# A change to a kernel

A Trainium2 kernel in Tile. Each change is traced through the code before it is run; then its result is given, and at the end why.

## The inputs

From the reference program:

~~~python
D_MODEL = 1024
BATCH = 1
SEQ = 256
DEPTH = 2
GRID_W = 64
CTX_LEN = 256
HEAD_DIM = 64
MIX_WIDTH = D_MODEL
A_HEADS = MIX_WIDTH // (2 * HEAD_DIM)
A_WIDTH = A_HEADS * HEAD_DIM
DECAY_LORA = 64
ICLR_LORA = 64
GATE_LORA = 128
B_HEADS = MIX_WIDTH // (2 * HEAD_DIM)
B_KV_HEADS = 2
WINDOW = 128
BLOCK = 128
C_HEADS = MIX_WIDTH // (2 * HEAD_DIM)
NA_KH = 8
NA_KW = 16
NA_QC = 16
NA_KC = 32
D_HEADS = MIX_WIDTH // (2 * HEAD_DIM)
D_KV_HEADS = 2
D_FF = 4 * D_MODEL
ROPE_BASE = 10000.0
NORM_EPS = 1e-6
GN_EPS = 64e-5
NEG_INF = -1e30
ATTN_SCALE = HEAD_DIM ** -0.5
N_EVEN = (DEPTH + 1) // 2
N_ODD = DEPTH // 2
A_IN = 3 * A_WIDTH + 2 * DECAY_LORA + 2 * ICLR_LORA + GATE_LORA
B_IN = (B_HEADS + 2 * B_KV_HEADS) * HEAD_DIM
C_IN = 3 * C_HEADS * HEAD_DIM
D_IN = (D_HEADS + 2 * D_KV_HEADS) * HEAD_DIM
EVEN_IN = A_IN + B_IN
ODD_IN = C_IN + D_IN
DEPTH_2 = 1
NSA_HEADS = 8
NSA_KV_GROUPS = 2
NSA_GROUP = NSA_HEADS // NSA_KV_GROUPS
NSA_HEAD_DIM = 64
ROPE_THETA = 500000.0
def setup_inputs(seed=0):
    out = dict(first_inputs(seed))
    for name, value in second_inputs(seed + 1).items():
        if name != "x":
            out[name + "_2"] = value
    return out
def setup_inputs(seed=0):
    import zlib
    import numpy as np
    out = dict(_drawn_inputs(seed))
    spreads = {}
    factors = {'a_w2': 8.0,
     'a_a0': 4.377,
     'a_gn_w': 3.195,
     'a_gn_b': 6.48,
     'b_sink': 8.0,
     'd_q_gain': 8.0,
     'd_k_gain': 8.0,
     'norm_mix_w_2': 4.207,
     'cmp_pe_k_2': 64.0,
     'cmp_pe_v_2': 64.0,
     'ret_gn_w_2': 8.0,
     'norm_ffn_w_2': 13.117,
     'ffn_conv_b_2': 26.881,
     'norm_final_w_2': 7.788,
     'c_rpb': 3.006}
    for name, (base, spread) in spreads.items():
        noise = np.random.default_rng([zlib.crc32(name.encode()), seed]).standard_normal(out[name].shape)
        drawn = base * np.exp(spread * noise) if base else spread * noise
        out[name] = jnp.asarray(drawn.astype(out[name].dtype))
    for name, factor in factors.items():
        out[name] = (out[name] * factor).astype(out[name].dtype)
    return out
~~~

## The kernel

This version passes the check below. Parts that the changes do not touch are left out, as marked.

~~~python
import math
from contextlib import ExitStack
import numpy as np
import concourse.bass as bass
import concourse.tile as tile
from concourse import mybir
from concourse._compat import with_exitstack
F32 = mybir.dt.float32
F32R = mybir.dt.float32r
AF = mybir.ActivationFunctionType
OP = mybir.AluOpType
AX = mybir.AxisListType
# ... lines 13 to 49 left out
    on = (d < 16)[:, None]
# ... lines 51 to 102 left out
_COFF, _CSIZE = {}, {}
# ... lines 104 to 123 left out
def body(ctx: ExitStack, tc: tile.TileContext, A, out, dbg=None):
    nc = tc.nc
    V, S, G, T = nc.vector, nc.scalar, nc.gpsimd, nc.tensor
    R = lambda ap: ap.bitcast(F32)
    cp = ctx.enter_context(tc.tile_pool(name="cp", bufs=1))
    sm = ctx.enter_context(tc.tile_pool(name="sm", bufs=4))
    psp = ctx.enter_context(tc.tile_pool(name="psp", bufs=1, space=PSUM))
# ... lines 131 to 137 left out
    B_D = ring(0, 1)
    B_S, B_P, B_O = ring(2, 3, 4), ring(5, 6), ring(7)
    B_N, B_A = ring(6, 7), ring(7)
# ... lines 141 to 145 left out
    def load_const(g, pool):
        t_ = pool.tile([128, _CSIZE[g]], F32, name="cst_" + g)
# ... lines 148 to 155 left out
    def vec(n, i=0, k=None):
        o, w = _PV[n]
        return pv[:, o + i:o + (w if k is None else i + k)]
# ... lines 159 to 162 left out
        G.tensor_scalar(r, x, scale, eps, op0=OP.mult, op1=OP.add)
# ... lines 164 to 167 left out
    def wraw(W, r0, kt, c0, n, name="raw"):
        t_ = hl[0].tile([128, 1024], F32, name=name, tag="raw", bufs=hl[1])
        v_ = t_[:, :kt * n].rearrange("p (k c) -> p k c", k=kt)
# ... lines 171 to 173 left out
        raw, _ = wraw(W, r0, kt, c0, n)
        hi = hl[0].tile([128, 1024], F32R, name="whi", tag="whi")
# ... lines 176 to 189 left out
        T.matmul(p_, wh, xh, start=first, stop=False)
        T.matmul(p_, wh, xl, start=False, stop=False)
        T.matmul(p_, wl, xh, start=False, stop=last)
    def mmX(p_, xh, xl, wh, wl, first, last):
        T.matmul(p_, xh, wh, start=first, stop=False)
        T.matmul(p_, xh, wl, start=False, stop=False)
        T.matmul(p_, xl, wh, start=False, stop=last)
    def gemm_T(W, cols, xh, xl, evac, halves=0, toks=(0, 512), kt=8):
# ... lines 198 to 200 left out
        while i < len(cols):
# ... lines 202 to 208 left out
            pts = [(B_H if grp < halves else B_D)("psT") for _ in take]
# ... lines 210 to 225 left out
        V.tensor_tensor(dst_l, src, R(dst_h), op=OP.subtract)
# ... lines 227 to 231 left out
        S.activation(th, vec(n), AF.Tanh, scale=0.5)
        t2 = sm.tile([128, 8], F32, name="sth2", tag="sth2", bufs=1)
        V.scalar_tensor_tensor(t2, th, 1.0, vec(n), op0=OP.add, op1=OP.mult)
        V.tensor_scalar(sT[:, :, i], t2, 0.5, None, op0=OP.mult)
    def ada_chunk(l, j, pool=None, bank=None):
        p_ = (bank or B_A)("psA")
# ... lines 238 to 250 left out
        q_ = (bank or B_A)("psA2")
# ... lines 252 to 259 left out
    def gain_vec(gname, l, part, who, name, o=0, n=8):
        t_ = cp.tile([128, n], F32, name=name)
        V.scalar_tensor_tensor(t_, adaT[l][:, 8 * part + o:8 * part + o + n, who], 1.0, vec(gname, 8 * l + o, n),
                               op0=OP.add, op1=OP.mult)
        return t_
    def bcast_rows(pool, tvec, name, tag, scale=1.0):
        o = pool.tile([128, 1024], F32, name=name, tag=tag)
        for h in range(2):
            p_ = B_N("psB")
# ... lines 269 to 271 left out
            S.activation(o[:, h * 512:(h + 1) * 512], p_, AF.Copy, scale=scale)
        return o
    def gain_rows(pool, gname, l, part, who, name, tag):
        t_ = sm.tile([128, 8], F32, name="gt_" + name, tag="gt", bufs=2)
        V.scalar_tensor_tensor(t_, adaT[l][:, 8 * part:8 * part + 8, who], 1.0, vec(gname, 8 * l, 8), op0=OP.add,
                               op1=OP.mult)
        return bcast_rows(pool, t_, "gr_" + name, tag)
    def gate_rows(pool, l, part, gname, who, name, tag):
        t_ = sm.tile([128, 8], F32, name="gt_" + name, tag="gt", bufs=2)
        V.tensor_tensor(t_, adaT[l][:, 8 * part:8 * part + 8, who], vec(gname, 8 * l, 8), op=OP.mult)
        return bcast_rows(pool, t_, "gr_" + name, tag, 32.0)
    def shift_rows(l, part, who, name):
        t_ = sm.tile([128, 8], F32, name="st_" + name, tag="gt", bufs=2)
        V.tensor_copy(t_, adaT[l][:, 8 * part:8 * part + 8, who])
        p_ = B_N("psSh")
        T.transpose(p_[0:8, 0:128], t_, ident)
# ... lines 288 to 290 left out
    def rstd_of(pieces, name):
        ss = sm.tile([128, 2], F32, name="ss" + name, tag="ss")
        for i, ap in enumerate(pieces):
# ... lines 294 to 300 left out
    HS = (slice(0, 512), slice(512, 1024))
    def diag_of(r, name):
        d = sm.tile([128, 128], F32, name="dg" + name, tag="dg", bufs=2)
        V.tensor_scalar(d, ident, r, 32.0, op0=OP.mult, op1=OP.mult)
        return d
    def norm_T(pool, h, grow, s8, uh, ul, name):
# ... lines 307 to 311 left out
        for half in range(2):
            p_ = B_N("psN")
            if s8 is not None:
                for j in range(4):
                    f = 4 * half + j
                    T.matmul(p_[:, j * 128:(j + 1) * 128], s8, ident[0:8, f:f + 1].to_broadcast([8, 128]),
                             start=j == 0, stop=False, skip_group_check=True)
            for j in range(4):
                f = 4 * half + j
                T.matmul(p_[:, j * 128:(j + 1) * 128], gx[:, f * 128:(f + 1) * 128], d, start=s8 is None, stop=True,
                         skip_group_check=True)
            fs = slice(4 * half, 4 * half + 4)
            split(uh[:, fs, :], ul[:, fs, :], p_.rearrange("p (f t) -> p f t", f=4))
    def post_norm_add(pool, h, o_parts, grow, name):
        r = rstd_of(o_parts, name)
        t_ = pool.tile([128, 1024], F32, name="pn" + name, tag="xn")
        for x, ap in zip(HS, o_parts):
            V.tensor_tensor(t_[:, x], ap, grow[:, x], op=OP.mult)
        for x in HS:
            V.scalar_tensor_tensor(h[:, x], t_[:, x], r, h[:, x], op0=OP.mult, op1=OP.add)
    opened = []
    def opool(name, bufs=1, side=None):
# ... lines 334 to 349 left out
    def hsrc(i):
        src = A["ctx"] if i < 2 else A["x"]
        return src[0, (i % 2) * 128:(i % 2) * 128 + 128, :]
    tok = lambda i: slice(i * 128, (i + 1) * 128)
    xT = un.tile([128, 8, 512], F32, name="xT", tag="xT", bufs=1)
    for i in range(4):
# ... lines 356 to 358 left out
        for half in range(2):
            p_ = B_6("psN")
            for j in range(4):
                f = 4 * half + j
                T.matmul(p_[:, j * 128:(j + 1) * 128], h_[:, f * 128:(f + 1) * 128], d, start=True, stop=True)
            o_ = xT[:, 4 * half:4 * half + 4, tok(i)]
            pv_ = p_.rearrange("p (f t) -> p f t", f=4)
            if half:
                V.tensor_copy(o_, pv_)
            else:
                S.activation(o_, pv_, AF.Copy)
    uh = up.tile([128, 8, 512], F32R, name="uh", tag="uh")
    ul = up.tile([128, 8, 512], F32R, name="ul", tag="ul")
    def modulated(kh):
        gs = {w: gain_vec("g_pre_mix", 0, 1, w, f"gs0{w}{kh}", 4 * kh, 4) for w in (LAT, CTX)}
        for j in range(4):
            f = 4 * kh + j
            u_ = un.tile([128, 512], F32, name="u_", tag="u_")
            for w in (CTX, LAT):
                c_ = slice(256 * (1 - w), 256 * (1 - w) + 256)
                if (j + w) % 2:
                    S.activation(u_[:, c_], xT[:, f, c_], AF.Identity, scale=gs[w][:, j:j + 1],
                                 bias=adaT[0][:, f, w:w + 1])
# ... lines 382 to 384 left out
            S.activation(uh[:, f, :], u_, AF.Copy)
            (G if j == 1 else V).tensor_tensor(ul[:, f, :], u_, R(uh[:, f, :]), op=OP.subtract)
    c0m = cp.tile([128, 15], F32, name="c0m")
    V.tensor_tensor(c0m, vec("a_mu_prev"), vec("a_mu_next"), op=OP.add)
# ... lines 389 to 398 left out
    def evac_a(j, p_):
        d_ = pT_of(j)
        S.activation(d_, p_, AF.Identity, scale=c0m[:, j:j + 1])
        V.scalar_tensor_tensor(s3(d_)[:, :, 1:256], s3(p_)[:, :, 0:255], vec("a_mu_prev", j, 1), s3(d_)[:, :, 1:256],
                               op0=OP.mult, op1=OP.add)
        V.scalar_tensor_tensor(s3(d_)[:, :, 0:255], s3(p_)[:, :, 1:256], vec("a_mu_next", j, 1), s3(d_)[:, :, 0:255],
                               op0=OP.mult, op1=OP.add)
        if j == 12:
            S.activation(d_, d_, AF.Tanh)
        if j == 14:
            S.activation(d_, d_, AF.Tanh, scale=0.5)
            V.tensor_scalar(d_, d_, 0.5, 0.5, op0=OP.mult, op1=OP.add)
    def rope_T(pool, x, pname, cname, sname):
        p_ = B_P("psR")
        T.matmul(p_[:, :256], cst[pname], x, start=True, stop=True)
        b_ = pool.tile([128, 256], F32, name="ropeb", tag="ropeb", bufs=2)
        V.tensor_tensor(b_, p_[:, :256], cst[sname], op=OP.mult)
        V.tensor_tensor(x, x, cst[cname], op=OP.mult)
        V.tensor_tensor(x, x, b_, op=OP.add)
    def v_rows(dst, src, n):
        p_ = B_P("psV")
# ... lines 420 to 437 stand in the diff
            v_rows(vBn, v_, 4)
    W_in = A["w_in_even"][0]
    pts = {}
    groups = ((2432, (("k", 0), ("v", 0))), (1920, (("q", 0), ("q", 1))), (2176, (("q", 2), ("q", 3))))
    ada_chunk(0, 0, un)
    ada_chunk(0, 2, un)
    for kh in range(2):
        modulated(kh)
# ... lines 446 to 449 left out
        for pr, (c0, tags) in enumerate(groups):
            wh, wl = ws[pr] if pr < 2 else wchunk(W_in, kh * 512, 4, c0, 256)
            for x in range(2):
                if kh == 0:
                    pts[pr, x] = B_6("psT")
                for k in range(4):
                    mmW(pts[pr, x], wh[:, k, x * 128:(x + 1) * 128], wl[:, k, x * 128:(x + 1) * 128],
                        uh[:, 4 * kh + k, :], ul[:, 4 * kh + k, :], kh + k == 0, kh == 1 and k == 3)
# ... lines 458 to 470 stand in the diff
            hs = heads[2 * pr:2 * pr + 2]
            pts, nm = [], sm.tile([128, 2], F32, name="nm", tag="nm")
# ... lines 473 to 480 stand in the diff
                if bias is not None:
                    for ap, o, n in bias(hd):
                        V.tensor_tensor(p_[:, o:o + n], p_[:, o:o + n], ap, op=OP.add)
                V.tensor_reduce(nm[:, x:x + 1], p_[:, :nk], axis=AX.X, op=OP.max, negate=True)
            if rq is not None:
                V.tensor_tensor(nm, nm, rq(hs), op=OP.mult)
            if sink is not None:
                V.tensor_tensor(nm, nm, sink(hs), op=OP.min)
            sums = sm.tile([128, 2], F32, name="sums", tag="sums")
            P = pool.tile([128, 2, nk], F32, name="P", tag="P", bufs=2)
            for x, hd in enumerate(hs):
                sc = 1.0 if rq is None else rq(hs)[:, x:x + 1]
                S.activation(P[:, x, :], pts[x][:, :nk], AF.Exp, bias=nm[:, x:x + 1], scale=sc,
                             accum_out=sums[:, x:x + 1])
            if sink is not None:
                es = sm.tile([128, 2], F32, name="es", tag="es")
                V.tensor_tensor(es, nm, sink(hs), op=OP.subtract)
# ... lines 498 to 502 left out
            PT = [pool.tile([128, nk], F32, name="PT", tag="PT", bufs=4) for x in range(2)]
            for x in range(2):
                tr = B_P("psP")
                for j in range(nt):
                    T.transpose(tr[:, j * 128:(j + 1) * 128], P[:, x, j * 128:(j + 1) * 128], ident)
                if x % 2:
                    V.tensor_copy(PT[x], tr[:, :nk])
                else:
                    S.activation(PT[x], tr[:, :nk], AF.Copy)
            for j in range(nt):
                for x, hd in enumerate(hs):
                    T.matmul(o_[x * 64:x * 64 + 64, pr * 128:pr * 128 + 128], vf(hd, j),
                             PT[x][:, j * 128:(j + 1) * 128], start=j == 0, stop=j == nt - 1)
        ov = o_[:, :256].rearrange("p (a t) -> p a t", a=2)
        S.activation(dst_h, ov, AF.Copy)
        V.tensor_tensor(dst_l, ov, R(dst_h), op=OP.subtract)
    moB = [mob.tile([128, 4, 512], F32R, name=n) for n in ("moBh", "moBl")]
    nsink = cp.tile([128, 8], F32, name="nsink")
    G.dma_start(nsink, bass.AP(tensor=A["b_sink"].tensor, offset=A["b_sink"].offset, ap=[[0, 128], [1, 8]]))
    V.tensor_scalar(nsink, nsink, -1.0, None, op0=OP.mult)
    def b_attn():
        for seq in (0, 1):
            for i in range(2):
# ... lines 526 to 542 stand in the diff
    proj_a = lambda js: gemm_T(W_in, [(j * 128, 128, j) for j in js], uh, ul, evac_a)
    proj_a((12, 13, 14) + tuple(x * 4 + t for t in range(4) for x in range(3)))
    cpool(cm_at, cm_attB, cm_u)
    cm_rw, rw = opool("rw", side="right")
# ... lines 547 to 557 left out
    V.tensor_scalar(hw0, vec("a_w0"), 0.5, None, op0=OP.mult)
    V.tensor_scalar(ha0, vec("a_a0"), 0.5, None, op0=OP.mult)
    V.tensor_scalar(hka, vec("a_k_a"), 0.5, None, op0=OP.mult)
# ... lines 561 to 563 left out
    def kappa(t):
        kk = kkt[t] = mix.tile([128, 512], F32, name=f"kk{t}", tag="kk", bufs=2)
        S.activation(kk, pT_of(4 + t), AF.Identity, scale=vec("a_k_k", t, 1))
        sq = rw.tile([128, 512], F32, name="sq", tag="sqk")
        V.tensor_tensor(sq, kk, kk, op=OP.mult)
# ... lines 569 to 575 left out
        p_ = B_PREP("psr")
# ... lines 577 to 580 left out
        p_ = B_PREP("psr")
        T.matmul(p_, cst["hsel2"][0:2, :], rnT, start=True, stop=True)
        V.tensor_tensor(kk, kk, p_, op=OP.mult)
# ... lines 584 to 587 left out
    for t_ in S0s:
        V.memset(t_, 0.0)
    s0n = [0]
    NY = 3
    TPs = [rw.tile([128, 2, 2, 2, 64], F32, name=f"TP{i}") for i in range(NY)]
# ... lines 593 to 599 stand in the diff
    def rwkv_par(n, t, d, s):
        nm = "f" if d == 0 else "b"
        y = n % NY
        pp, pi = B_PREP, B_INV[y]
        kk, bv, rT, kT, vT = kkt[t], bvt[t], pT_of(t), pT_of(4 + t), pT_of(8 + t)
        col = d * 4 + t
        x64 = slice(64 * d, 64 * d + 64)
        tk = slice(256 * s, 256 * s + 256)
        tl = lambda shape, name, tag, bufs=1: rw.tile(shape, F32, name=name, tag=tag, bufs=bufs)
# ... lines 609 to 611 left out
        S.activation(sg, pw, AF.Tanh, scale=0.5, bias=hw0[:, col:col + 1])
# ... lines 613 to 619 left out
        S.activation(E1, cs, AF.Exp, scale=-hc)
        lam = tl([128, 4], "lam", f"lam{y}")
        G.tensor_copy(lam, c4(E1)[:, :, 63 if d == 0 else 0])
        G.tensor_tensor(sg, cs, sg, op=OP.subtract)
        S.activation(sg, sg, AF.Exp, scale=-hc)
        S.activation(cs, cs, AF.Exp, scale=hc)
# ... lines 626 to 628 left out
        S.activation(ic, pa, AF.Tanh, scale=0.5, bias=ha0[:, col:col + 1])
# ... lines 630 to 642 left out
        else:
            V.tensor_tensor(ic, ic, bv[:, tk], op=OP.add)
            V.scalar_tensor_tensor(ic, ic, vec("a_r_k", t, 1), rT[:, tk], op0=OP.mult, op1=OP.mult)
# ... lines 646 to 654 left out
        for c in range(4):
            for hh in range(2):
                T.matmul(gp[hh][:, c * 128:(c + 1) * 128], bk8[HF[hh], c * 128:(c + 1) * 128], kr[HF[hh], :, c, :],
# ... lines 658 to 663 left out
        for e in range(2):
            G.tensor_tensor(GA[HF[e]].rearrange("p h c x -> p (h c) x"),
                            GK[HF[e], :, :, e, :].rearrange("p h c x -> p (h c) x"),
                            cst["i64"][HF[e], None, :].to_broadcast([64, 4, 64]), op=OP.add)
        p_ = pp("pbk")
        for c in range(4):
            T.transpose(p_[:, c * 128:(c + 1) * 128], bk8[:, c * 128:(c + 1) * 128], ident)
        for hh in range(2):
            o4 = Gt[:, hh, :, :, 64:128].rearrange("p c e x -> p (c e) x")
            S.activation(o4, p_.rearrange("p (c hx) -> p c hx", c=4)[:, :, 64 * hh:64 * hh + 64], AF.Copy)
        KX = tl([128, 2, 2, 128], "KX", f"KQ{y}")
        RHS = tl([128, 2, 2, 2, 64], "RHS", f"RHS{y}")
        p_ = pp("pkv")
# ... lines 677 to 682 left out
        S.activation(KX[:, :, :, 0:64], pk4, AF.Copy)
        S.activation(RHS[64:128, :, :, 0, :], pv4[0:64], AF.Copy)
        S.activation(RHS[0:64, :, :, 1, :], pv4[64:128], AF.Copy)
        for e in range(2):
            G.memset(RHS[HF[e], :, :, e, :], 0.0)
# ... lines 688 to 690 left out
        for hh in range(2):
            for c in range(2):
                for e in range(2):
                    T.matmul(p4[HF[e], hh, c, :], GK[:, hh, c, e, :], RHS[:, hh, c, e, :], start=True, stop=True)
        S.activation(KX[:, :, :, 64:128], p4, AF.Copy)
        lv = cst["lv_" + nm]
        def lvb(i, sl=slice(0, 128)):
# ... lines 698 to 701 left out
        src = Sx
        for i in range(1, 6):
            for e in range(2):
                V.transpose(TP[HF[e], :, :, e, :].rearrange("p h c x -> p (h c) x"), f4(src[HF[e]]))
                for c in range(2):
                    S.activation(SP[HF[c], :, e, c, :], src[HF[e], :, c, :], AF.Copy)
            q4 = q3(pi("pq"))
            for hh in range(2):
                for c in range(2):
                    T.matmul(q4[HF[c], hh], GA[:, hh, c, :], TP[:, hh, c].rearrange("p e x -> p (e x)"), start=True,
# ... lines 712 to 714 left out
            src = q3(pi("psx"))
            for hh in range(2):
                for e in range(2):
                    T.matmul(src[HF[e], hh], Qm[:, hh, e, :], SP[:, hh, e].rearrange("p c x -> p (c x)"), start=True,
                             stop=True)
        for e in range(2):
            S.activation(SP[HF[e], :, :, e, :], src[HF[e]], AF.Copy)
        p5 = pi("pwu").rearrange("p (h c x) -> p h c x", h=2, c=2)
        for hh in range(2):
            for c in range(2):
                for e in range(2):
                    T.matmul(p5[HF[e], hh, c, :], SP[:, hh, c, e, :], KX[:, hh, c, :], start=True, stop=True)
        for e in range(2):
            S.activation(TP[HF[e], :, :, e, :], p5[HF[e], :, :, 0:64], AF.Copy)
            S.activation(RHS[HF[e], :, :, e, :], p5[HF[e], :, :, 64:128], AF.Copy, scale=-1.0)
        QM = tl([128, 4, 128], "QM", f"KQ{y}")
        for e in range(2):
            p6 = pi("pqm")[:, :256].rearrange("p (c x) -> p c x", c=2)
            for c in range(2):
                for hh in range(2):
                    T.matmul(p6[HF[hh], c, :], TP[:, hh, c, e, :], Gt[:, hh, c, e, :], start=True, stop=True)
            V.tensor_tensor(QM[:, e::2, 0:64], kr[:, 1, e::2, :], p6[:, :, 0:64], op=OP.subtract)
            V.tensor_tensor(QM[:, e::2, 64:128], cst["i64"][:, None, :].to_broadcast([128, 2, 64]), p6[:, :, 64:128],
                            op=OP.subtract)
# ... lines 739 to 743 left out
    def rwkv_rec(n, t, d, s, st):
# ... lines 745 to 766 left out
        for e in range(2):
            src = yp[0:64].rearrange("p (c e) h x -> p c e (h x)", e=2)[:, :, e, :]
            dst = yN[HF[e], 2 * s:2 * s + 2, :]
# ... lines 770 to 782 left out
    def rwkv_out(t, ss=(0, 1)):
# ... lines 784 to 791 left out
        V.tensor_tensor(y3, y3, mu[:, :2 * n, None].to_broadcast([128, 2 * n, 64]), op=OP.subtract)
# ... lines 793 to 798 left out
        p_ = B_A("pyt")
# ... lines 800 to 839 left out
    if dbg == "mix0":
        for t in range(8):
            m_ = (moA if t < 4 else moB)[0]
            nc.sync.dma_start(out[0, 128 * (t % 2):128 * (t % 2) + 128, (t // 2) * 256:(t // 2) * 256 + 256],
                              R(m_[:, t % 4, 256:512]))
# ... lines 845 to 853 left out
    def proj_rows(W, x_of, tiles, done, order=(0, 1, 2, 3), between=None):
        ps = {i: B_O0("pso") for i in tiles}
        for n_, q in enumerate(order):
# ... lines 857 to 860 left out
        if between is not None:
# ... lines 862 to 868 left out
    def ff1_evac(pool, hh, hl_, p_, n):
# ... lines 870 to 873 left out
        V.tensor_tensor(hl_, r_, R(hh), op=OP.subtract)
# ... lines 875 to 881 left out
    def after_mix0(i, parts):
        post_norm_add(un, h[i], parts, gr[who(i)], f"pm0{i}")
        norm_T(un, h[i], gn[who(i)], s8[who(i)], uh[:, :, tok(i)], ul[:, :, tok(i)], f"f0{i}")
# ... lines 885 to 906 left out
    for b in range(8):
# ... lines 908 to 911 left out
        for i in range(4):
            for ch in range(2):
# ... lines 914 to 918 left out
                if b == 0:
                    S.activation(a_, p_, AF.Copy)
# ... lines 921 to 927 left out
    for i in range(4):
        norm_T(un, h[i], gn[who(i)], s8[who(i)], uh[:, :, tok(i)], ul[:, :, tok(i)], f"m1{i}")
# ... lines 930 to 937 left out
    cm_mx, mx = opool("mx1", side="left")
    cm_at, at = opool("at1", side="right")
    moh = mop.tile([128, 8, 256], F32R, name="mo1h")
    mol = mop.tile([128, 8, 256], F32R, name="mo1l")
# ... lines 942 to 949 stand in the diff
        ws = wrows(W, 0, 8, c0, n)
        for i in tiles:
            p_ = B_D("psX")
            for k in range(8):
                mmX(p_[:, :n], uh[:, k, i * 128:(i + 1) * 128], ul[:, k, i * 128:(i + 1) * 128], *ws[k], k == 0, k == 7)
            evac(i, p_)
    gemm_T(W_in, [(512 + t * 128, 128, t) for t in range(4)], uh, ul, lambda t, p_: S.activation(kC[:, t, :], p_, AF.Copy),
           halves=2)
    gemm_T(W_in, [(t * 128, 128, t) for t in range(4)], uh, ul,
           lambda t, p_: S.activation(qC[:, t, :], p_[:, :256], AF.Copy, scale=0.125), toks=(256, 512))
    rows_gemm(W_in, 1024, 512, range(4), lambda i, p_: S.activation(vC[:, i, :], p_, AF.Copy))
    load_const("c2", mx)
    rpb = A["c_rpb"][0]
    ssq = mx.tile([128, 2, 8], F32, name="ssq")
    ssk = mx.tile([128, 4, 2], F32, name="ssk")
    rT_ = mx.tile([128, 8, 219], F32, name="rpbT")
    for ql in range(2):
# ... lines 967 to 981 stand in the diff
        for g in range(2):
# ... lines 983 to 1003 stand in the diff
        for i in range(4):
            T.matmul(s_[:, i * 2:i * 2 + 2], sq[:, i * 128:(i + 1) * 128], cst["hsel"], start=True, stop=True)
        V.tensor_copy(ssk, s_[:, 0:8].rearrange("p (i x) -> p i x", i=4))
        rk = rsqrt(ssk.rearrange("p i x -> p (i x)"), 1.0 / 64, EPS, 8, "rk")
        p2 = B_P("prk")
        for i in range(4):
            T.transpose(p2[0:2, i * 128:(i + 1) * 128], rk[:, 2 * i:2 * i + 2], ident)
        rkT = sm.tile([2, 512], F32, name="rkT", tag="junk4", bufs=1)
# ... lines 1012 to 1020 stand in the diff
    r_ = rsqrt(ssq.rearrange("p i x -> p (i x)"), 1.0, 64 * EPS, 16, "rq")
    V.tensor_copy(rqd.rearrange("p i x -> p (i x)"), r_)
# ... lines 1023 to 1031 stand in the diff
            ada_chunk(1, 8 + 2 * i + g, bank=B_D)
    cpool(cm_at, cm_mx)
    cpool(cm_u)
    cm_u, up = opool("u2", side="right")
    cm_un, un = opool("un2", side="right")
# ... lines 1037 to 1044 left out
    tok = lambda i: slice(i * 128, (i + 1) * 128)
    def after_mix1(i, parts):
        post_norm_add(un, hx[i], parts, grm, f"pm1{i}")
        norm_T(un, hx[i], gnf, s8f, uh[:, :, tok(i)], ul[:, :, tok(i)], f"f1{i}")
    proj_rows(A["w_out"][1], lambda k, i: (moh[:, k, tok(i)], mol[:, k, tok(i)]), range(2), after_mix1)
# ... lines 1050 to 1053 left out
    for b in range(8):
# ... lines 1055 to 1058 left out
        for i in range(2):
            for ch in range(2):
                for k in range(4):
                    mmX(pacc[i][ch], hh[:, k, tok(i)], hlo[:, k, tok(i)], *ws[ch][k], b == 0 and k == 0,
# ... lines 1063 to 1072 left out
    def drow(pool, n, name, tag):
        t_ = pool.tile([128, 1024], F32, name=name, tag=tag)
        G.dma_start(t_, bass.AP(tensor=A[n].tensor, offset=A[n].offset, ap=[[0, 128], [1, 1024]]))
        return t_
    gns = drow(res, "norm_mix_w_2", "gns", "h0")
    for i in range(2):
        norm_T(un, hx[i], gns, None, uh[:, :, tok(i)], ul[:, :, tok(i)], f"s0{i}")
    cpool(cm_un)
    cm_ss, ss_ = opool("ss", side="left")
    load_const("c3", ss_)
    oTh = ss_.tile([128, 4, 256], F32R, name="oTh")
    oTl = ss_.tile([128, 4, 256], F32R, name="oTl")
    cm_ns, ns = opool("ns", side="left")
# ... lines 1086 to 1092 stand in the diff
    G.memset(XC, 0.0)
    def evac_cmp(x, p_):
        for par in range(2):
            for g in range(2):
                src = p_[64 * g:64 * g + 64, par:256:2]
                for a in range(2):
                    S.activation(XC[64 * par:64 * par + 64, x, 8 * a:8 * a + 8, g, 0:15],
                                 src[:, 8 * a:8 * a + 120].rearrange("p (c j) -> p j c", j=8), AF.Copy)
        pe = vec("cmp_pe_k_2" if x == 0 else "cmp_pe_v_2")
        V.tensor_tensor(XC[:, x].rearrange("p j g c -> p j (g c)"), XC[:, x].rearrange("p j g c -> p j (g c)"),
                        pe[:, :, None].to_broadcast([128, 16, 32]), op=OP.add)
    def evac_n(tag, p_):
        nm, t = tag
        if nm == "c":
            evac_cmp(t, p_)
# ... lines 1108 to 1117 stand in the diff
            pg = B_P("pgn")
            for i in range(2):
                T.transpose(pg[:, 24 * i:24 * i + 24], th[0:24, 128 * i:128 * i + 128], ident[0:24, 0:24])
            V.tensor_scalar(gN.rearrange("p i c -> p (i c)"), pg[:, 0:48], 0.5, 0.5, op0=OP.mult, op1=OP.add)
        else:
            v_ = sm.tile([128, 512], F32, name="vtmp", tag="junk4", bufs=1)
            S.activation(v_[:, :256], p_[:, :256], AF.Copy)
            v_rows(vN[:, t], v_, 2)
# ... lines 1126 to 1129 left out
    for x, nm in enumerate("kv"):
# ... lines 1131 to 1135 left out
    h4 = ns.tile([128, 512], F32, name="h4")
    S.activation(h4, ph, AF.Copy)
    hid = B_P("hid")
    for j in range(4):
        T.matmul(hid[:, 32 * j:32 * j + 32], h4[:, 128 * j:128 * j + 128], cst["sel32"], start=True, stop=True)
    hx_ = ns.tile([128, 128], F32, name="hx_")
    hq = ns.tile([128, 128], F32, name="hq")
    S.activation(hx_, hid[:, :128], AF.Copy)
    S.activation(hq, hid[:, :128], AF.Square)
    V.tensor_scalar(hq, hq, 0.044715, 1.0, op0=OP.mult, op1=OP.add)
    V.tensor_tensor(hq, hq, hx_, op=OP.mult)
    S.activation(hq, hq, AF.Tanh, scale=math.sqrt(2.0 / math.pi))
    V.scalar_tensor_tensor(hq, hq, 1.0, hx_, op0=OP.add, op1=OP.mult)
    hidk = ns.tile([128, 2, 32], F32, name="hidk")
    V.tensor_scalar(hidk.rearrange("p a b -> p (a b)"), hq[:, 0:64], 0.5, None, op0=OP.mult)
    hidv = ns.tile([128, 2, 2, 4, 16], F32, name="hidv")
# ... lines 1152 to 1154 left out
    w2k = ns.tile([128, 2, 2, 64], F32, name="w2k")
    w2v = ns.tile([128, 2, 64], F32, name="w2v")
# ... lines 1157 to 1159 left out
    pc = B_P("pc")
# ... lines 1161 to 1164 left out
    kcb = ns.tile([128, 2, 2, 16], F32, name="kcb")
# ... lines 1166 to 1168 left out
    vcb = ns.tile([128, 8, 64], F32, name="vcb")
    V.tensor_tensor(vcb, pc[:, 64:128][:, None, :].to_broadcast([128, 8, 64]),
                    cst["m16"][:, :, None].to_broadcast([128, 8, 64]), op=OP.mult)
    def n_attn(i):
        nt, nk = i + 1, 128 * (i + 1)
        g3 = gN[:, i, :].rearrange("p (h j) -> p h j", j=3)
        sc = B_S("psC")
        for t in range(4):
            T.matmul(sc[:, t * 32:t * 32 + 32], qN[:, t, tok(i)], kcb[:, t // 2].rearrange("p e c -> p (e c)"), start=True,
                     stop=True)
        Pc = at.tile([128, 8, 16], F32, name="Pc", tag="Pc")
# ... lines 1180 to 1182 left out
        V.tensor_reduce(mx_, Pc, axis=AX.X, op=OP.max)
        V.tensor_tensor(Pc, Pc, mx_[:, :, None].to_broadcast([128, 8, 16]), op=OP.subtract)
        S.activation(Pc, Pc, AF.Exp)
        su = sm.tile([128, 8], F32, name="suc", tag="va")
        V.tensor_reduce(su, Pc, axis=AX.X, op=OP.add)
# ... lines 1188 to 1191 left out
        tp = B_P("ptc")
        T.transpose(tp[:, :128], Pc.rearrange("p h c -> p (h c)"), ident)
        PcT = at.tile([128, 128], F32, name="PcT", tag="PcT")
        S.activation(PcT, tp[:, :128], AF.Copy)
        for g in range(2):
            o_ = B_O("psO")
            for pr in range(2):
                t = 2 * g + pr
                hs = [2 * t, 2 * t + 1]
                T.matmul(o_[:, pr * 128:(pr + 1) * 128], vcb[:, 2 * t:2 * t + 2].rearrange("p e d -> p (e d)"), PcT,
                         start=pr == 0, stop=False, skip_group_check=True)
                nm = sm.tile([128, 4], F32, name="nmn", tag="nmn")
                pts = []
# ... lines 1205 to 1213 stand in the diff
                P = at.tile([128, 4, 256], F32, name="P", tag="P", bufs=2)[:, :, :nk]
                su = sm.tile([128, 4], F32, name="sun", tag="sun")
                for x in range(2):
                    for w in range(2):
                        q = 2 * x + w
                        S.activation(P[:, q, :], pts[x][:, w, :nk], AF.Exp, bias=nm[:, q:q + 1], accum_out=su[:, q:q + 1])
# ... lines 1220 to 1224 left out
                PT = [at.tile([128, 512], F32, name="PT", tag="PT", bufs=4) for x in range(2)]
                wj = [(w, j) for w in range(2) for j in range(nt)]
                for x in range(2):
                    tr = B_P("psP")
                    for n_, (w, j) in enumerate(wj):
                        T.transpose(tr[:, n_ * 128:(n_ + 1) * 128], P[:, 2 * x + w, j * 128:(j + 1) * 128], ident)
                    n_ = 128 * len(wj)
                    (V.tensor_copy if x else lambda a, b: S.activation(a, b, AF.Copy))(PT[x][:, :n_], tr[:, :n_])
                for n_, (w, j) in enumerate(wj):
# ... lines 1234 to 1238 left out
            S.activation(oTh[:, 2 * g:2 * g + 2, tok(i)], ov, AF.Copy)
            V.tensor_tensor(oTl[:, 2 * g:2 * g + 2, tok(i)], ov, R(oTh[:, 2 * g:2 * g + 2, tok(i)]), op=OP.subtract)
    for i in range(2):
        n_attn(i)
    qk = ss_.tile([128, 2, 4, 256], F32, name="qk", tag="qk")
# ... lines 1244 to 1246 left out
    V.tensor_scalar(hg, vec("ret_gn_w_2"), 0.5, None, op0=OP.mult)
    def evac_r(j, p_):
        x, hd = divmod(j, 4)
        S.activation(qk[:, x, hd, :], p_[:, :256], AF.Copy, scale=1.0 if x == 0 else 128 ** -0.5)
        rope_T(sm, qk[:, x, hd, :], "p_ret", "ret_cos", "ret_sin")
    gemm_T(W_in, [(1304 + j * 128, 128, j) for j in range(8)], uh, ul, evac_r, toks=(0, 256))
    for ch in range(2):
        rows_gemm(W_in, 2328 + ch * 512, 512, range(2),
                  lambda i, p_: S.activation(vR[:, i, ch * 512:(ch + 1) * 512], p_, AF.Copy))
    def evac_g(j, p_):
        th = sm.tile([128, 256], F32, name="thg", tag="ropeb", bufs=2)
        S.activation(th, p_[:, :256], AF.Tanh, scale=0.5)
        V.scalar_tensor_tensor(th, th, 1.0, p_[:, :256], op0=OP.add, op1=OP.mult)
        S.activation(sgr[:, j, :], th, AF.Identity, scale=hg[:, j:j + 1])
# ... lines 1261 to 1263 left out
    def gate_in(part, name):
        gm = ss_.tile([128, 8, 256], F32, name=name, tag="gm")
        def ev(j, p_):
            S.activation(gm[:, j, :], p_[:, :256], AF.Tanh, scale=0.5)
# ... lines 1268 to 1279 left out
    for hd in range(4):
        q_, k_ = qk[:, 0, hd, :], qk[:, 1, hd, :]
        PT = r2.tile([128, 2, 256], F32, name="PTr", tag="PTr", bufs=2)
        p_ = B_S("psSr")
        T.matmul(p_[:, 0:256], k_[:, 0:128], q_, start=True, stop=True)
        T.matmul(p_[:, 256:384], k_[:, 128:256], q_[:, 128:256], start=True, stop=True)
        dk = cst["decay"][:, hd * 256:(hd + 1) * 256]
        V.tensor_tensor(PT[:, 0, :], p_[:, 0:256], dk, op=OP.mult)
        V.tensor_tensor(PT[:, 1, 0:128], p_[:, 256:384], dk[:, 0:128], op=OP.mult)
        p_ = B_P("pso")
        mv = sm.tile([128, 2], F32, name="mv", tag="ss")
        for i in range(2):
            o = p_[:, i * 256:(i + 1) * 256]
            for jt in range(i + 1):
                T.matmul(o, PT[:, jt, (i - jt) * 128:(i - jt) * 128 + 128], vR[:, jt, hd * 256:(hd + 1) * 256],
                         start=jt == 0, stop=jt == i)
        p3 = p_.rearrange("p (i x) -> p i x", i=2)
        V.tensor_reduce(mv, p3, axis=AX.X, op=OP.add)
        V.tensor_scalar(mv, mv, 1.0 / 256, None, op0=OP.mult)
        va = sm.tile([128, 2], F32, name="var", tag="nm")
        for i in range(2):
            o = oN[i][:, hd * 256:(hd + 1) * 256]
            V.tensor_scalar(o, p3[:, i, :], mv[:, i:i + 1], None, op0=OP.subtract)
# ... lines 1303 to 1305 left out
        for i in range(2):
            o = oN[i][:, hd * 256:(hd + 1) * 256]
            V.tensor_scalar(o, o, rs[:, i:i + 1], None, op0=OP.mult)
        p_ = B_S("psT")
        for e in range(2):
            for i in range(2):
                T.transpose(p_[:, e * 256 + i * 128:e * 256 + i * 128 + 128],
                            oN[i][:, hd * 256 + e * 128:hd * 256 + e * 128 + 128], ident)
        o_ = r2.tile([128, 512], F32, name="orr", tag="orr", bufs=2)
        V.tensor_tensor(o_, p_, sgr[:, 2 * hd:2 * hd + 2, :].rearrange("p a t -> p (a t)"), op=OP.mult)
        split(orh[:, 2 * hd:2 * hd + 2, :].rearrange("p a t -> p (a t)"),
              orl[:, 2 * hd:2 * hd + 2, :].rearrange("p a t -> p (a t)"), o_)
    gm = gate_in(1, "gmb")
    mgh = ss_.tile([128, 8, 256], F32R, name="mgh", tag="qk")
    mgl = ss_.tile([128, 8, 256], F32R, name="mgl", tag="vR")
    def evac_yb(j, p_):
        t_ = r2.tile([128, 256], F32, name="yb", tag="yb", bufs=2)
        V.tensor_tensor(t_, p_[:, :256], gm[:, j, :], op=OP.mult)
        V.tensor_tensor(t_, t_, accv(j), op=OP.add)
        split(mgh[:, j, :], mgl[:, j, :], t_)
# ... lines 1326 to 1331 left out
    def after_mix2(i, parts):
        for q in range(2):
            V.tensor_tensor(hx[i][:, q * 512:(q + 1) * 512], hx[i][:, q * 512:(q + 1) * 512], parts[q], op=OP.add)
        norm_T(un, hx[i], gnf2, None, uh[:, :, tok(i)], ul[:, :, tok(i)], f"s1{i}")
    proj_rows(A["w_mix_out_2"][0], lambda k, i: (mgh[:, k, tok(i)], mgl[:, k, tok(i)]), range(2), after_mix2)
# ... lines 1337 to 1341 left out
    def conv(dst, p_, c):
        w_ = lambda j: vec("ffn_conv_w_2", j * 44 + c, 1)
        S.activation(dst, p_, AF.Identity, scale=w_(2), bias=vec("ffn_conv_b_2", c, 1))
        V.scalar_tensor_tensor(dst[:, 1:], p_[:, 0:255], w_(1), dst[:, 1:], op0=OP.mult, op1=OP.add)
        V.scalar_tensor_tensor(dst[:, 2:], p_[:, 0:254], w_(0), dst[:, 2:], op0=OP.mult, op1=OP.add)
    def up_pair(j0, hh, hlo, o):
        wg, wv = [[wchunk(W_up, k0 * 128, 4, c, 256) for k0 in (0, 4)] for c in (j0 * 128, 2816 + j0 * 128)]
        for j in range(2):
            p_ = B_D("psU")
            for q, w in enumerate((wg, wv)):
# ... lines 1352 to 1360 left out
            S.activation(th, cg, AF.Tanh, scale=0.5)
# ... lines 1362 to 1371 left out
    for b in range(6):
# ... lines 1373 to 1375 left out
        nk = 4 if b < 5 else 2
# ... lines 1377 to 1388 left out
        V.tensor_scalar(grow_, grow_, r, 32.0, op0=OP.mult, op1=OP.mult)
# ... lines 1390 to 1416 left out
~~~

## The check

Each version is built for the chip and then run in the instruction-level simulator with its race detector on. The run must end, and the outputs must be finite and agree with the reference within bounds. A version can fail by a data race, a semaphore race, a deadlock, NaN or inf, wrong values, a read of memory that it has not written, or a refusal by the build. The simulator fills memory that was never written with NaN and refuses most reads of bytes that still belong to an earlier tile. Tile gives a tile its slot at its first write; tiles of one tag take their slots in the order in which the code first writes them, while other ready work may be reordered; a deadlock over slots is found when the kernel is built.

## Change 1, to the kernel above

~~~diff
--- before.py
+++ after.py
@@ -420,18 +420,28 @@
         for i in range(n):
             T.transpose(p_[:, i * 128:(i + 1) * 128], src[:, i * 128:(i + 1) * 128], ident)
         S.activation(dst, p_[:, :n * 128].rearrange("p (i f) -> p i f", i=n), AF.Copy)
-    def swap_halves(dst, src):
-        V.tensor_copy(dst[0:64], src[64:128])
-        V.tensor_copy(dst[64:128], src[0:64])
+    HF = (slice(0, 64), slice(64, 128))
+    def stack_q(dst, src):
+        for x in range(2):
+            S.activation(dst[HF[x], x, :], src[HF[x]], AF.Copy)
+            V.tensor_tensor(dst[HF[1 - x], x, :], src[HF[x]], R(dst[HF[x], x, :]), op=OP.subtract)
+    def stack_k(dh, dl, src):
+        for g in range(2):
+            for x in (g, 1 - g):
+                S.activation(dh[HF[x], g, :], src[HF[g]], AF.Copy)
+                V.tensor_tensor(dl[HF[x], g, :], src[HF[g]], R(dh[HF[g], g, :]), op=OP.subtract)
     def evac_b(tag, p_):
         nm, t = tag
         if nm == "q":
-            S.activation(qB[:, t, :], p_, AF.Copy, scale=0.125)
-            rope_T(sm, qB[:, t, 256:512], "p_ax", "ax_cos", "ax_sin")
+            q_ = attB.tile([128, 512], F32, name="qB_", tag="qB_", bufs=2)
+            S.activation(q_, p_, AF.Copy, scale=0.125)
+            rope_T(sm, q_[:, 256:512], "p_ax", "ax_cos", "ax_sin")
+            stack_q(qB[:, 2 * t:2 * t + 2, :], q_)
         elif nm == "k":
-            S.activation(kB[:, 0, :], p_, AF.Copy)
-            rope_T(sm, kB[:, 0, 256:512], "p_ax", "ax_cos", "ax_sin")
-            swap_halves(kB[:, 1, :], kB[:, 0, :])
+            k_ = attB.tile([128, 512], F32, name="kB_", tag="qB_", bufs=2)
+            S.activation(k_, p_, AF.Copy)
+            rope_T(sm, k_[:, 256:512], "p_ax", "ax_cos", "ax_sin")
+            stack_k(kB[0], kB[1], k_)
         else:
             v_ = sm.tile([128, 512], F32, name="vtmp", tag="junk4", bufs=1)
             S.activation(v_, p_, AF.Copy)
@@ -458,13 +468,13 @@
     cpool(cm_un)
     cm_attB, attB = opool("attB", side="left")
     cm_at, at = opool("at0", side="right")
-    qB = attB.tile([128, 4, 512], F32, name="qB")
-    kB = attB.tile([128, 2, 512], F32, name="kB")
+    qB = attB.tile([128, 8, 512], F32R, name="qB")
+    kB = [attB.tile([128, 2, 512], F32R, name=n) for n in ("kBh", "kBl")]
     vBn = attB.tile([128, 4, 128], F32, name="vBn")
     for pr in range(3):
         for x in range(2):
             evac_b(groups[pr][1][x], pts[pr, x])
-    def attn4(pool, heads, qf, kf, vf, nk, dst_h, dst_l, sink=None, bias=None, rq=None, flip=None):
+    def attn4(pool, heads, qk, vf, nk, dst_h, dst_l, sink=None, bias=None, rq=None, flip=None):
         nt = nk // 128
         o_ = B_O("psO")
         for pr in range(2):
@@ -473,8 +483,9 @@
             for x, hd in enumerate(hs):
                 p_ = B_S("psS")
                 pts.append(p_)
-                for kap, o in kf(hd):
-                    T.matmul(p_[:, o:o + kap.shape[-1]], qf(hd), kap, start=True, stop=flip is None)
+                prs = qk(hd)
+                for y, (qa, ka) in enumerate(prs):
+                    T.matmul(p_[:, :nk], qa, ka, start=y == 0, stop=flip is None and y == len(prs) - 1)
                 if flip is not None:
                     ap, o, n = flip(hd)
                     T.matmul(p_[:, o:o + n], cst["flip"], ap, start=False, stop=True)
@@ -526,17 +537,15 @@
                 for g in range(2):
                     tok = seq * 256 + i * 128
                     heads = [4 * g + x for x in range(4)]
-                    qf = lambda hd: qB[64 * (hd % 2):64 * (hd % 2) + 64, hd // 2, tok:tok + 128]
-                    def kf(hd):
-                        t_ = kB[64 * (hd % 2):64 * (hd % 2) + 64, 0 if hd % 2 == g else 1, :]
-                        return [(t_[:, 0:256], 0)] if seq == 0 else [(t_, 0)]
+                    nk = 512 if seq else 256
+                    qk = lambda hd: [(qB[:, hd, tok:tok + 128], kB[a][:, g, :nk]) for a in range(2)]
                     vf = lambda hd, j: vBn[:, j, g * 64:g * 64 + 64]
                     bias = None
                     if seq:
                         m_ = cst["bandA"] if i == 0 else cst["bandB"]
                         o = 256 + 128 if i == 0 else 256
                         bias = lambda hd: [(m_, o, 128)]
-                    attn4(at, heads, qf, kf, vf, 512 if seq else 256,
+                    attn4(at, heads, qk, vf, nk,
                           moB[0][:, 2 * g:2 * g + 2, tok:tok + 128], moB[1][:, 2 * g:2 * g + 2, tok:tok + 128],
                           sink=lambda hs: nsink[:, hs[0]:hs[0] + 2], bias=bias)
     b_attn()
@@ -593,7 +602,6 @@
     SPs = [rw.tile([128, 2, 2, 2, 64], F32, name=f"SP{i}") for i in range(NY)]
     for t_ in TPs + SPs:
         V.memset(t_, 0.0)
-    HF = (slice(0, 64), slice(64, 128))
     hc = CDEC * 0.5
     c4 = lambda ap: ap.rearrange("p (c x) -> p c x", c=4)
     c22 = lambda ap: ap.rearrange("p (c e x) -> p c e x", c=2, e=2)
@@ -942,8 +950,8 @@
     kC = mx.tile([128, 4, 512], F32, name="kC")
     qC = mx.tile([128, 4, 256], F32, name="qC")
     vC = mx.tile([128, 4, 512], F32, name="vC")
-    kD = mx.tile([128, 2, 512], F32, name="kD")
-    qD = mx.tile([128, 4, 256], F32, name="qD")
+    kD = [mx.tile([128, 2, 512], F32R, name=n) for n in ("kDh", "kDl")]
+    qD = mx.tile([128, 8, 256], F32R, name="qD")
     vD = mx.tile([128, 4, 128], F32, name="vD")
     W_in = A["w_in_odd"][0]
     def rows_gemm(W, c0, n, tiles, evac):
@@ -967,15 +975,15 @@
         nc.sync.dma_start(rT_[64 * ql:64 * ql + 64], bass.AP(
             tensor=rpb.tensor, offset=rpb.offset + (5 - ql) * 31 + 15 - 63, ap=[[1, 64], [465, 8], [1, 219]]))
     def c_attn(i, g):
-        bC = mx.tile([128, 4, 256], F32, name="bC", tag="bC", bufs=2)
+        bC = mx.tile([128, 4, 256], F32, name="bC", tag="bC", bufs=1)
         r0 = rT_[:, 4 * g:4 * g + 4, 62 * (1 - i):62 * (1 - i) + 157]
         rows = bass.AP(tensor=r0.tensor, offset=r0.offset, ap=[list(r0.ap[0]), [219, 4], [31, 4], [1, 64]])
         G.tensor_tensor(bC.rearrange("p x (r c) -> p x r c", r=4), rows,
                         cst["colm"][:, None, None, :].to_broadcast([128, 4, 4, 64]), op=OP.add)
         half = lambda hd: slice(64 * (hd % 2), 64 * (hd % 2) + 64)
         ts_ = slice(i * 128, (i + 1) * 128)
-        attn4(at, [4 * g + x for x in range(4)], lambda hd: qC[half(hd), hd // 2, ts_],
-              lambda hd: [(kC[half(hd), hd // 2, :], 0)], lambda hd, j: vC[:, j, hd * 64:hd * 64 + 64], 512,
+        attn4(at, [4 * g + x for x in range(4)], lambda hd: [(qC[half(hd), hd // 2, ts_], kC[half(hd), hd // 2, :])],
+              lambda hd, j: vC[:, j, hd * 64:hd * 64 + 64], 512,
               moh[:, 2 * g:2 * g + 2, ts_], mol[:, 2 * g:2 * g + 2, ts_],
               flip=lambda hd: (bC[:, hd % 4, :], 256, 256))
     for i in range(2):
@@ -983,21 +991,24 @@
             c_attn(i, g)
             ada_chunk(1, 4 + 2 * i + g, bank=B_D)
     def evac_qd(t, p_):
-        S.activation(qD[:, t, :], p_[:, :256], AF.Identity, scale=vec("d_q_gain"))
+        q_ = mx.tile([128, 256], F32, name="qD_", tag="qD_", bufs=1)
+        S.activation(q_, p_[:, :256], AF.Identity, scale=vec("d_q_gain"))
         sq = sm.tile([128, 512], F32, name="sqd", tag="junk4", bufs=1)
         S.activation(sq[:, :256], p_[:, :256], AF.Square)
         s_ = B_P("pssq")
         for i in range(2):
             T.matmul(s_[:, i * 2:i * 2 + 2], sq[:, i * 128:(i + 1) * 128], cst["hsel"], start=True, stop=True)
         V.tensor_copy(ssq[:, :, 2 * t:2 * t + 2], s_[:, 0:4].rearrange("p (i x) -> p i x", i=2))
-        rope_T(sm, qD[:, t, :], "p_ax", "ax_cos", "ax_sin")
+        rope_T(sm, q_, "p_ax", "ax_cos", "ax_sin")
+        stack_q(qD[:, 2 * t:2 * t + 2, :], q_)
     def evac_kvd(tag, p_):
         if tag == "v":
             v_ = sm.tile([128, 512], F32, name="vtmp", tag="junk4", bufs=1)
             S.activation(v_, p_, AF.Copy)
             v_rows(vD, v_, 4)
             return
-        S.activation(kD[:, 0, :], p_, AF.Identity, scale=vec("d_k_gain"))
+        k_ = mx.tile([128, 512], F32, name="kD_")
+        S.activation(k_, p_, AF.Identity, scale=vec("d_k_gain"))
         sq = sm.tile([128, 512], F32, name="sqd", tag="junk4", bufs=1)
         S.activation(sq, p_, AF.Square)
         s_ = B_P("pssk")
@@ -1012,9 +1023,9 @@
         V.tensor_copy(rkT, p2[0:2, :])
         p3 = B_P("prb")
         T.matmul(p3, cst["hsel2"][0:2, :], rkT, start=True, stop=True)
-        V.tensor_tensor(kD[:, 0, :], kD[:, 0, :], p3, op=OP.mult)
-        rope_T(sm, kD[:, 0, 256:512], "p_ax", "ax_cos", "ax_sin")
-        swap_halves(kD[:, 1, :], kD[:, 0, :])
+        V.tensor_tensor(k_, k_, p3, op=OP.mult)
+        rope_T(sm, k_[:, 256:512], "p_ax", "ax_cos", "ax_sin")
+        stack_k(kD[0], kD[1], k_)
     gemm_T(W_in, [(2048, 128, "k"), (2176, 128, "v")], uh, ul, evac_kvd)
     gemm_T(W_in, [(1536 + t * 128, 128, t) for t in range(4)], uh, ul, evac_qd, toks=(256, 512))
     rqd = mx.tile([128, 2, 8], F32, name="rqd")
@@ -1023,9 +1034,7 @@
     for i in range(2):
         for g in range(2):
             ts_ = slice(i * 128, (i + 1) * 128)
-            half = lambda hd: slice(64 * (hd % 2), 64 * (hd % 2) + 64)
-            attn4(at, [4 * g + x for x in range(4)], lambda hd: qD[half(hd), hd // 2, ts_],
-                  lambda hd: [(kD[half(hd), 0 if hd % 2 == g else 1, :], 0)],
+            attn4(at, [4 * g + x for x in range(4)], lambda hd: [(qD[:, hd, ts_], kD[a][:, g, :]) for a in range(2)],
                   lambda hd, j: vD[:, j, g * 64:g * 64 + 64], 512,
                   moh[:, 4 + 2 * g:6 + 2 * g, ts_], mol[:, 4 + 2 * g:6 + 2 * g, ts_],
                   rq=lambda hs: rqd[:, i, hs[0]:hs[0] + 2])
@@ -1086,7 +1095,8 @@
     cm_at, at = opool("at2", side="right")
     W_in = A["w_in_2"][0]
     qN = ns.tile([128, 4, 256], F32, name="qN")
-    kN = ns.tile([128, 2, 2, 256], F32, name="kN")
+    qS = ns.tile([128, 8, 256], F32R, name="qS")
+    kN = [ns.tile([128, 2, 2, 256], F32R, name=n) for n in ("kNh", "kNl")]
     vN = ns.tile([128, 2, 2, 128], F32, name="vN")
     XC = ns.tile([128, 2, 16, 2, 16], F32, name="XC")
     gN = ns.tile([128, 2, 24], F32, name="gN")
@@ -1108,10 +1118,12 @@
         elif nm == "q":
             S.activation(qN[:, t, :], p_[:, :256], AF.Copy, scale=0.125)
             rope_T(sm, qN[:, t, :], "p_nsa", "nsa_cos", "nsa_sin")
+            stack_q(qS[:, 2 * t:2 * t + 2, :], qN[:, t, :])
         elif nm == "k":
-            S.activation(kN[:, t, 0, :], p_[:, :256], AF.Copy)
-            rope_T(sm, kN[:, t, 0, :], "p_nsa", "nsa_cos", "nsa_sin")
-            swap_halves(kN[:, t, 1, :], kN[:, t, 0, :])
+            k_ = ns.tile([128, 256], F32, name="kN_", tag="kN_", bufs=1)
+            S.activation(k_, p_[:, :256], AF.Copy)
+            rope_T(sm, k_, "p_nsa", "nsa_cos", "nsa_sin")
+            stack_k(kN[0][:, :, t, :], kN[1][:, :, t, :], k_)
         elif nm == "g":
             th = sm.tile([128, 512], F32, name="thn", tag="junk4", bufs=1)
             S.activation(th[0:24, :256], p_[0:24, :256], AF.Tanh, scale=0.5)
@@ -1205,9 +1217,8 @@
                 for x, hd in enumerate(hs):
                     p_ = B_S("psS")
                     pts.append(p_.rearrange("p (w k) -> p w k", w=2))
-                    for w in range(2):
-                        T.matmul(pts[x][:, w, :nk], qN[64 * x:64 * x + 64, t, tok(i)],
-                                 kN[64 * x:64 * x + 64, w, 0 if x == g else 1, :nk], start=True, stop=True)
+                    for a in range(2):
+                        T.matmul(pts[x][:, :, :nk], qS[:, hd, tok(i)], kN[a][:, g, :, :nk], start=a == 0, stop=a == 1)
                     dg = pts[x][:, :, nk - 128:nk]
                     V.tensor_tensor(dg, dg, cst["causal"][:, None, :].to_broadcast([128, 2, 128]), op=OP.add)
                     V.tensor_reduce(nm[:, 2 * x:2 * x + 2], pts[x][:, :, :nk], axis=AX.X, op=OP.max, negate=True)
~~~

### Trace

1. Hunks in order.
 - Hunk 1: `swap_halves` goes; `HF`, `stack_q`, `stack_k` arrive; `evac_b` uses scratch tag `qB_` (bufs=2, pool attB) for k and q.
 - Hunk 2: qB becomes [128,8,512] F32R, kB two F32R tiles; `attn4` takes `qk`.
 - Hunk 3: score matmuls loop over `prs`.
 - Hunk 4: B attention passes 128-row pairs.
 - Hunk 5: the later `HF` definition goes.
 - Hunk 6: kD and qD change likewise.
 - Hunk 7: bC bufs 2→1; C passes a single pair.
 - Hunks 8, 9: scratch `qD_` (bufs=1) and `kD_`, then stacking.
 - Hunk 10: D attention passes pairs.
 - Hunks 11, 12: qS, two kN tiles, scratch `kN_` (bufs=1).
 - Hunk 13: NSA scores for both w in one matmul.

2. Does the stacked product equal q·k? For head 2t, x=0: `dst[HF[x], x, :]` puts q_hi in partitions 0-63, and `dst[HF[1 - x], x, :]` puts q_lo in 64-127. For x=1 the halves swap. `stack_k` with g=0 writes k_hi(0) on both halves of `dh[:, 0]` and k_lo(0) on both halves of `dl[:, 0]`; g=1 runs x=1, then x=0. Contraction over 128 rows gives (q_hi+q_lo)·k_hi for a=0, and the same times k_lo for a=1. The sum is all four terms. Values hold.

3. Is each half written before it is read? For g=1 the first trip is x=1: dh[64:128,1] is written, then `R(dh[HF[g], g, :])` reads dh[64:128,1]. On x=0 the same source is read again. Each of the eight q columns has both halves written: t=0 gives 0,1 and t=3 gives 6,7. Nothing in the read range is unwritten.

4. Operand rules for the subtract: both SBUF inputs start at HF[x] (or HF[g]), the same quadrant, so the two-quadrant hang of the Trainium skill's VectorE page cannot arise. Only the output starts elsewhere. Each matmul operand is F32R and produced by an F32R-typed write, as `uh` and `ul` are by `split`.

5. Head mapping. Old B read kB partitions of hd%2, slot 0 if hd%2==g, so kv head g; new reads `kB[a][:, g, :nk]`. For seq=0, nk=256; for seq=1, 512, as before. Head 5 reads qB column 5, from t=2, x=1, the same data as hd//2=2, hd%2=1. D is identical in form. The mapping agrees.

6. Accumulation flags. B seq=1: a=0 start, a=1 stop, both over [:, :nk]. C has len(prs)=1 and flip set: start=True, stop=False, then flip stop=True over columns 256-511. Unchanged for C, and its operands are still F32.

7. NSA. `stack_k(kN[0][:, :, t, :], ...)` gives dh[:, g, :] = kN[:, g, t, :]; reading `kN[a][:, g, :, :nk]` yields [128,2,nk] over w. Output `pts[x][:, :, :nk]` is two runs at stride 256: 256 columns for i=0, 512 for i=1, inside one 2 KiB bank. Start on a=0 then accumulate on a=1 touches the same columns. This holds.

8. `HF` is now bound before evac_b and still visible to the rwkv code. `tok` inside b_attn is an integer used by the immediately called lambda. Closures are consumed at once.

9. Space. attB: qB +8 KiB, kB +4, qB_ +4. mx: kD +4, qD +4, qD_ +1, kD_ +2, bC -4, net +7. ns: qS +8, kN +4, kN_ +1. Totals of the pools are left out, so no sum can be formed.

10. bC with one buffer: the next c_attn's GpSimd write must wait for the flips of the previous four heads. Those flips depend on nothing later, so this only costs overlap.

11. Slot question for `qB_`. Tag order is k, q0, q1, q2, q3, with two slots: k and q0 take them, and q1's `S.activation(q_, p_, ...)` waits until k_ is released. k_ is released only after stack_k, which follows `rope_T`, which needs a bank from `B_P("psR")`. Are those banks free? At that moment up to five of the six `pts[pr, x] = B_6("psT")` tiles are still live, in a PSUM pool with bufs=1. Previously every evacuation wrote straight into qB with no slot to wait for, so any bank could be emptied out of order.

12. Banks by hand. The definition of B_6 is left out. Its name and its six simultaneously live psT tiles require six banks; B_A is bank 7 and B_N is 6, 7, so the complement of the auxiliary banks is 0-5. Before psT, the xT loop makes 4·2 = 8 calls of `B_6("psN")`, so a rotating ring stands at 8 mod 6 = 2. Then k→2, v→3, q0→4, q1→5, q2→0, q3→1. `B_P = ring(5, 6)` has no printed call before k's rope, so the first psR asks for bank 5, which q1 holds.

13. Following that through: psR needs bank 5; bank 5 is released by q1's evacuation; that needs the third `qB_` slot; that needs k_ released; that needs rope's matmul into psR. q0 cannot give a slot earlier: its own psR is the third B_P call (k, psV, q0), on bank 5 again, after k's psR. The cycle closes with no exit by reordering, since order within a tag is fixed. Had B_6 been banks 1-6, bank 5 would belong to q0, which has a slot, and the cycle would not form; that is the uncertainty.

14. The other scratch tags. D's gemm_T has halves=0, so its tiles use B_D, banks 0 and 1, while rope and pssq use 5 and 6. `qD_` with one buffer drains t=0, then t=1, with no shared bank. `kD_` is made once, since tag "v" returns early. NSA's gemm call is left out; its `kN_` has one buffer and the printed projection rings give no evident tie to bank 5.

15. Weighing. The algebra, mapping, operands and flags hold. Space is open. The strongest fault is the slot cycle between the two-buffer `qB_` tag and PSUM bank 5, fixed by first-write order and found at build. It rests on B_6 being 0-5 with a rotating start. The forecast is a deadlock at build, with a fair chance that the hidden ring differs and the version passes.

Verdict before the run: it deadlocks (chance of passing: 39 in 100).

### Result

The version deadlocked.

~~~text
DeadlockException: Deadlock detected!
Tile qB__627 (needed by I-628, InstActivation from kernel.py::437) is waiting for a slot of tag 'qB_' (without tag= or offset=, a tile's tag is its name) of pool 'attB' (bufs=2); all of that tag's slots are held by kB__591, qB__615.
Tile psR_593 (needed by I-594, InstMatmult from kernel.py::413) is waiting for a slot of tag 'b5' of pool 'psp' (bufs=1); all of that tag's slots are held by psT_421.
Tile psT_1344 (needed by I-1346, InstMatmult from kernel.py::190) is waiting for a slot of tag 'b0' of pool 'psp' (bufs=1); all of that tag's slots are held by psT_440.
Tile psT_1345 (needed by I-1358, InstMatmult from kernel.py::190) is waiting for a slot of tag 'b1' of pool 'psp' (bufs=1); all of that tag's slots are held by psT_453.
Tile whi_1403 (needed by I-1405, InstActivation from kernel.py::178) is waiting for a slot of tag 'whi' (without tag= or offset=, a tile's tag is its name) of pool 'hl0' (bufs=2); all of that tag's slots are held by whi_1334, whi_1340.
Tile raw_1507 (needed by I-1508, InstDMACopy from kernel.py::171) is waiting for a slot of tag 'raw' (without tag= or offset=, a tile's tag is its name) of pool 'hl0' (bufs=3); all of that tag's slots are held by raw_1401, raw_1437, raw_1472.
If the tiles on a line above must be live at the same time, raise bufs= for their tag or give some of them another tag.
  line 1424, in kernel: with tile.TileContext(nc, schedule_with_timeline_sim=True) as tc:
~~~

## Trying a fix

Steps 11 to 13 found it: qB__627 is q1's scratch, kept out by kB__591 and qB__615; psR_593 is k's rope, kept off b5 by psT_421, q1's bank. A repair must empty b5 before any scratch waits; evacuating q0 and q1 first costs no space.

~~~diff
--- before.py
+++ after.py
@@ -472,5 +472,5 @@
     kB = [attB.tile([128, 2, 512], F32R, name=n) for n in ("kBh", "kBl")]
     vBn = attB.tile([128, 4, 128], F32, name="vBn")
-    for pr in range(3):
+    for pr in (1, 0, 2):
         for x in range(2):
             evac_b(groups[pr][1][x], pts[pr, x])
~~~

With pairs in the order 1, 0, 2, q0 and q1 take the two `qB_` slots, q1's copy frees b5, and q0's rope can run; k then waits only for q0's release. The `B_P` calls stay six, so later banks keep their turn, and no byte is added. What may still show is a fault hidden so far: the left-out NSA call with one `kN_` buffer could form a like cycle. Chance of passing: 72 in 100.

The patched version passed the check.

The run confirms that order 1, 0, 2 removes the deadlock; the patched version was not run on a chip. The patch cures the fault for the check and keeps the whole change, with k now placed after q0 and q1. "A repair must empty b5" is too strong: k's rope could use another bank. "only for q0's release" is too narrow: q1's release also frees a slot. `B_6` is left out, but the message shows that `psT_421` is q1's: the copies of k and q0 already hold their slots, v's copy is not among the waits, and 421 is the lowest of the three psT numbers still held.

## Why change 1 failed

The deciding rule is that a tile waits for a free slot of its tag, and that tiles of one tag are first written in the code's order; both come from the message and the check's text. In the passing kernel q and k were evacuated straight into `qB` and `kB`. Those evacuations waited for no rotating slot, so the bank that k's rope needed could always be drained.

On a chip. The build stops while the instructions are being ordered, so no program exists and nothing reaches a chip.

The trace in hindsight. Steps 11 to 13 decided it. Step 11 errs in saying "Previously every evacuation wrote straight into qB with no slot to wait for", which holds for the q tiles only: k went into `kB` and v into the one-buffer `vtmp`. Step 13's alternative is counted correctly: in a ring of banks 1 to 6 after eight calls, k takes 3, v 4 and q0 5. Step 12 rested on the left-out `B_6`; the message's psT tiles on `b5`, `b0` and `b1` fit its count for q1, q2 and q3, and the patched version's pass agrees with it.

To carry over. When a direct evacuation is rerouted through a scratch tag with fewer slots than live PSUM tiles, follow each scratch tile that holds a slot to its release, and check that at least one can be released without a bank held by a tile whose evacuation waits for that tag.
